# A change to a kernel

A Trainium2 kernel in raw Bass. Each change is traced through the code before it is run; then its result is given, and at the end why.

## The inputs

From the reference program:

~~~python
D_MODEL = 1024
BATCH = 1
SEQ = 128
DEPTH = 2
DEC_BATCH = 1
DEC_SEQ = 512
PAST_LEN = 128
GRID_W = 64
N_MIXERS = 2
N_DA = (DEPTH + 1) // 2
N_ML = DEPTH // 2
DA_HEADS = 8
DA_DK = 64
DA_DV = 2 * DA_DK
DA_QK = DA_HEADS * 2 * DA_DK
DA_V = DA_HEADS * DA_DV
ML_HEADS = 4
ML_DK = D_MODEL // 2 // ML_HEADS
ML_DV = D_MODEL // ML_HEADS
ML_QK = ML_HEADS * ML_DK
ML_V = ML_HEADS * ML_DV
ML_GATES = 2 * 2 * ML_HEADS
ML_IN = 2 * ML_QK + 2 * ML_V + ML_GATES
ML_CHUNK = 64
CONV_W = 3
D_FF = 2816
Q_BLOCK = 128
ROPE_THETA = 10000.0
ALPHA = (2 * DEPTH) ** 0.25
BETA = (8 * DEPTH) ** -0.25
EPS = 1e-5
kernel_name = 'hybrid_diffattn_mlstm_dit_step'
~~~

The reference program's inputs, by name, type and shape:

~~~text
x_prompt: float32 [1, 128, 1024]
x_sample: float32 [1, 512, 1024]
c: float32 [1, 1024]
cache_k: float32 [1, 1, 128, 8, 2, 64]
cache_v: float32 [1, 1, 128, 8, 128]
state_C: float32 [1, 1, 2, 4, 128, 256]
state_n: float32 [1, 1, 2, 4, 128]
state_m: float32 [1, 1, 2, 4]
c_ctx: float32 [1024]
ada_w: float32 [2, 1024, 6144]
ada_b: float32 [2, 6144]
ln_g: float32 [2, 2, 1024]
ln_b: float32 [2, 2, 1024]
da_w_qkv: float32 [1, 1024, 3072]
da_lam: float32 [1, 4, 64]
da_subln: float32 [1, 128]
da_w_o: float32 [1, 1024, 1024]
ml_w_in: float32 [1, 1024, 3088]
ml_conv_w: float32 [1, 3, 1024]
ml_conv_b: float32 [1, 1024]
ml_b_gate: float32 [1, 16]
ml_norm_w: float32 [1, 4, 256]
ml_w_out: float32 [1, 1024, 1024]
ffn_w_up: float32 [2, 1024, 5632]
ffn_conv_w: float32 [2, 3, 5632]
ffn_conv_b: float32 [2, 5632]
ffn_w_down: float32 [2, 2816, 1024]
~~~

## The kernel

This version passes the check below. Parts that the changes do not touch are left out, as marked.

~~~python
import math
from contextlib import ExitStack
import numpy as np
import concourse.bass as bass
from concourse import mybir
F32 = mybir.dt.float32
F32R = mybir.dt.float32r
ALU = mybir.AluOpType
ACT = mybir.ActivationFunctionType
AX = mybir.AxisListType
P = 128
D = 1024
KT = D // P
CTX, LAT = 128, 512
PAST = 128
C0, L0 = 1, CTX + 2
TP = 644
# ... lines 18 to 21 left out
DA_HEADS, DK = 8, 64
ML_HEADS, MDK, MDV = 4, 128, 256
GRID_W = 64
DEPTH = 2
ALPHA = (2 * DEPTH) ** 0.25
EPS = 1e-5
LAM_INIT = 0.8 - 0.6 * math.exp(-0.3 * 0)
QSCALE = DK ** -0.5
KSCALE = MDK ** -0.5
# ... lines 31 to 37 stand in the diff
V_FCW = V_LNB + DEPTH * 2 * KT
V_FCB = V_FCW + DEPTH * 2 * 3 * 2 * GH
V_MCW = V_FCB + DEPTH * 2 * 2 * GH
V_MCB = V_MCW + 3 * KT
V_SUB = V_MCB + KT
V_MNW = V_SUB + 1
V_N0 = V_MNW + KT
V_M0 = V_N0 + 2 * ML_HEADS
V_BG = V_M0 + 2 * ML_HEADS
V_LAM = V_BG + 16
V_COND = V_LAM + 4 * DK
NV = V_COND + 2 * KT
# ... lines 50 to 61 left out
SPANS = ((C0, C0 + CTX, 0), (L0, L0 + LAT, 1))
def _turn_uses():
# ... lines 64 to 76 left out
    return {u: n for n, u in enumerate(order)}
# ... lines 78 to 82 left out
def _ml_uses():
# ... lines 84 to 97 left out
    return {u: n for n, u in enumerate(order)}
# ... lines 99 to 104 left out
ML_ORDER = [at for _, at in sorted((_ml_unit(what, h), 6 * h + c) for h in range(ML_HEADS)
                                   for c, what in enumerate(("q", "k", "v0", "v1", "o0", "o1")))]
GCOL = ((0, 4), (32, 12), (64, 0), (96, 8))
def hybrid_step(nc, a, o):
    ctx = ExitStack()
    with ctx:
        def sb(name, shape, dt=F32, scope=ctx):
            return scope.enter_context(nc.sbuf_tensor(name, shape, dt))
        def ps(name, shape, scope=ctx):
            return scope.enter_context(nc.psum_tensor(name, shape, F32))
        def sem(name):
            return ctx.enter_context(nc.semaphore(name))
        X = sb("X", [P, KT, TP])
        Hh = sb("Hh", [P, KT, TP], F32R)
        Hl = sb("Hl", [P, KT, TP], F32R)
# ... lines 120 to 122 left out
        vec = sb("vec", [P, NV])
        ident = sb("ident", [P, P])
        ones = sb("ones", [P, P])
        mean_w = sb("mean_w", [P, P])
        cond = sb("cond", [P, KT, 2])
        mods = sb("mods", [P, DEPTH * NMOD, 2])
        la = sb("la", [P, KT, 2])
        lb = sb("lb", [P, KT, 2])
# ... lines 131 to 138 left out
        h32 = [h32t[:, k, :] for k in range(2)]
        with ExitStack() as s:
            Gh = sb("Gh", [P, GH, TP], F32R, s)
            Gl = sb("Gl", [P, GH, TP], F32R, s)
            fus = [sb(f"fus{k}", [P, TP + 2], F32, s) for k in range(2)]
            fcv = [sb(f"fcv{k}", [P, TP], F32, s) for k in range(2)]
            fsg = sb("fsg", [P, TP], F32, s)
            fpr = sb("fpr", [P, TP], F32, s)
# ... lines 147 to 156 stand in the diff
            v32 = sb("v32", [P, TP], F32, s)
            Qh = [sb(f"Qh{k}", [P, TP], F32R, s) for k in range(2)]
            Ql = [sb(f"Ql{k}", [P, TP], F32R, s) for k in range(2)]
            KW = TP - 2 + PAST
            Kh = [sb(f"Kh{k}", [P, KW], F32R, s) for k in range(2)]
            Kl = [sb(f"Kl{k}", [P, KW], F32R, s) for k in range(2)]
            Vh = [sb(f"Vh{k}", [P, 6, P], F32R, s) for k in range(2)]
            Vl = [sb(f"Vl{k}", [P, 6, P], F32R, s) for k in range(2)]
# ... lines 165 to 208 left out
                wgl = sb("wgl", [P, KT, GROWS], F32R, g)
            hO = sb("hO", [P, 2, TP], F32, s)
            sig = sb("sig", [P, 2, TP], F32, s)
            hOt = [hO[:, k, :] for k in range(2)]
            gr = [O32m[0:GR, k, :] for k in range(6)]
        pj = [ps(f"pj{k}", [P, 2, 512]) for k in range(1)]
        with ExitStack() as s:
            pj.append(ps("pj1", [P, 2, 512], s))
# ... lines 217 to 223 stand in the diff
            psS = ps("psS", [P, 3 * 512], s)
            psT = ps("psT", [P, 2, 512], s)
            psO = ps("psO", [P, 512], s)
        with ExitStack() as s:
            mS = ps("mS", [P, 2, 512], s)
            mT = ps("mT", [P, 2, 512], s)
            mO = ps("mO", [P, 2, 512], s)
        vec_in, xin, const_in, perm_in, rope_in, ckv_in = (
            sem(n) for n in ("vec_in", "xin", "const_in", "perm_in", "rope_in", "ckv_in"))
        w_landed = [sem(f"w_landed{k}") for k in range(2)]
        w_hi, w_lo = sem("w_hi"), sem("w_lo")
        tile_done = sem("tile_done")
# ... lines 236 to 247 stand in the diff
            sem(n) for n in ("sx_ready", "mu_done", "musq_ready", "sq_ready", "ss_ready", "va_done", "var_ready", "rstd_ready",
                             "rstd_psum", "xn_ready"))
        conv_ready, silu_ready, prod_ready, g_hi, g_ready = (
            sem(n) for n in ("conv_ready", "silu_ready", "prod_ready", "g_hi", "g_ready"))
        out_done, y_ready = sem("out_done"), sem("y_ready")
        lam_prod, lam_exp = sem("lam_prod"), sem("lam_exp")
        sc_done, nmax_ready, exp_ready, att_ready = (sem(n) for n in ("sc_done", "nmax_ready", "exp_ready", "att_ready"))
        t_full, t_free = sem("t_full"), sem("t_free")
        at_hi = sem("at_hi")
        roped, qk_hi, qk_ready, v_hi = (sem(n) for n in ("roped", "qk_hi", "qk_ready", "v_hi"))
        kv_out = [sem("k_out"), sem("v_out")]
        ck_split, sc_part = sem("ck_split"), sem("sc_part")
        ckc_hi = sem("ckc_hi")
        o_full, o_free, osq_ready, onorm, rms_ready = (
            sem(n) for n in ("o_full", "o_free", "osq_ready", "onorm", "rms_ready"))
        (wg_in, wg_clear, tri_in, wgh_ready, wg_ready, g_done, g_copied, ax_ready, ln_ready, lf_ready, a_ready, gm_ready, gx_ready,
         gq_ready, ab_ready, mt_full, mt_free, ms_done, ma_ready, mk_ready, me_ready, mat_hi, mo_full, mo_free,
         msq_ready, mrstd, mconv, msilu, mq_hi, ml_split, mc_hi, c0_in, c0_split, mv_full, mv_hi, mv_lo, c_out, mout_done, sig_ready) = (
            sem(n) for n in (
# ... lines 267 to 273 left out
        def loop(eng, n, body):
            with eng.Fori(0, n) as i:
                body(i)
        @block.sync
        def _(sp):
            sp.dma_start(vec[:, :], a["vecs"]).then_inc(vec_in, 16)
            sp.dma_start(ident[:, :], a["mats"][:, 0]).then_inc(const_in, 16)
            def load(src, pair, k, width, first=False):
                if not first:
                    sp.wait_ge(w_lo, 2 * pair + k - 1)
                sp.dma_start(wraw[k][:, 0:width], src).then_inc(w_landed[k], 16)
            def load_mod():
                w = a["w_ada"]
                for u in range(AS):
                    sp.dma_start(awr[u][:, :, :].rearrange("p a n -> p (a n)"), w[u]).then_inc(aw_landed[u], 16)
# ... lines 289 to 295 stand in the diff
            def load_run(w, base, n, width, at=0):
                def body(i):
                    for k in range(2):
                        load(w[bass.ds(2 * i + k + at, 1)].rearrange("a p n -> p (a n)"), base // 2 + i, k, width)
                loop(sp, n // 2, body)
            load_mod()
            sp.dma_start(perm[:, :], a["mats"][:, 1]).then_inc(perm_in, 16)
            sp.dma_start(rope[:, :, :], a["rope"]).then_inc(rope_in, 16)
# ... lines 304 to 313 left out
            sp.dma_start(wgf[:, :, :], a["w_gate"]).then_inc(wg_in, 16)
            sp.dma_start(trm[:, :, :], a["mats"][:, 4:6]).then_inc(tri_in, 16)
            for v, at in enumerate(ML_ORDER):
# ... lines 317 to 319 left out
            sp.dma_start(o["state_n"], nst[:, :, :].rearrange("p d h -> p (d h)")).then_inc(out_done, 16)
            for d in range(2):
                sp.dma_start(o["state_m"][4 * d:4 * d + 4].rearrange("(a c) -> a c", c=1), mst[32 * d:32 * d + 4, :]).then_inc(out_done, 16)
            for j in range(KT):
                sp.wait_ge(y_ready, j + 1)
                sp.dma_start(o["yT"][:, j], X[:, j, :]).then_inc(out_done, 16)
            sp.wait_ge(out_done, 16 * (KT + 3))
            for w in range(2):
                sp.wait_ge(kv_out[w], 16 * DA_HEADS)
            sp.wait_ge(c_out, 32 * ML_HEADS)
        @block.gpsimd
        def _(pool):
            nc.gpsimd.memset(ones[:, :], 1.0)
            nc.gpsimd.memset(mean_w[:, :], 1.0 / D).then_inc(ones_ready, 1)
            def split_run(base, n, width):
                def body(i):
                    for k in range(2):
                        pool.wait_ge(w_hi, base + 2 * i + k + 1)
                        nc.gpsimd.tensor_tensor(wlo[k][:, 0:width], wraw[k][:, 0:width],
                                                whi[k][:, 0:width].bitcast(F32), ALU.subtract).then_inc(w_lo, 1)
# ... lines 340 to 349 left out
            def output_lo(src, h_inst):
                def body(j):
                    pool.wait_ge(h_hi, KT * h_inst + j + 1)
                    lo, x, hi = (t[:, bass.ds(j, 1), :].rearrange("p a t -> p (a t)") for t in (Hl, src, Hh))
                    nc.gpsimd.tensor_tensor(lo, x, hi.bitcast(F32), ALU.subtract).then_inc(o_ready, 1)
                loop(pool, KT, body)
            def out_split(base, n, width, first):
                for i in range(first, KT):
                    k = i % 2
                    pool.wait_ge(w_hi, base + i + 1)
                    nc.gpsimd.tensor_tensor(wlo[k][:, 0:width], wraw[k][:, 0:width],
                                            whi[k][:, 0:width].bitcast(F32), ALU.subtract).then_inc(w_lo, 1)
# ... lines 362 to 365 left out
            def add_square(n, j):
                pool.wait_ge(sq_ready, KT * n + j + 1)
                if j == 1:
                    if n:
                        pool.wait_ge(va_done, n)
                    nc.gpsimd.tensor_tensor(ss[:, :], sqj[0][:, :], sqj[1][:, :], ALU.add).then_inc(ss_ready, 1)
                else:
                    pool.wait_ge(ss_ready, ADDS * n + j - 1)
                    nc.gpsimd.tensor_tensor(ss[:, :], ss[:, :], sqj[j % 2][:, :], ALU.add).then_inc(ss_ready, 1)
            def h_lo(inst):
                for j in range(KT):
                    pool.wait_ge(h_hi, KT * inst + j + 1)
                    nc.gpsimd.tensor_tensor(Hl[:, j, :], h32[j % 2][:, :], Hh[:, j, :].bitcast(F32), ALU.subtract).then_inc(h_ready, 1)
            def residual(j):
                nc.gpsimd.tensor_scalar(X[:, j, :], X[:, j, :], xa[:, j:j + 1], xb[:, j:j + 1], ALU.mult,
                                        ALU.add).then_inc(x_ready, 1)
            def split_one(v, width):
                pool.wait_ge(w_hi, v + 1)
                nc.gpsimd.tensor_tensor(wlo[v % 2][:, 0:width], wraw[v % 2][:, 0:width],
                                        whi[v % 2][:, 0:width].bitcast(F32), ALU.subtract).then_inc(w_lo, 1)
# ... lines 386 to 403 left out
        def _(pe):
            mm = nc.tensor.matmul
            def tile(pair, k, ks, n_k=KT, src=None, pairs=1, read=None):
                v = 2 * pair + k
                hi, lo = src or (Hh, Hl)
                out = pj[k if pairs == 2 else 0]
                if ks[0] == 0:
                    pe.wait_ge(w_lo, v + 1)
                    if read is None and (not isinstance(v, int) or v > 0):
# ... lines 413 to 415 left out
                for j in ks:
                    wh, wl = whi[k][:, j * P:(j + 1) * P], wlo[k][:, j * P:(j + 1) * P]
                    for n, (w, x) in enumerate(((wh, hi), (wh, lo), (wl, hi))):
                        for c in range(2):
                            last = mm(out[:, c, 0:HALF], w, x[:, j, c * HALF:(c + 1) * HALF],
                                      start=(j == 0 and n == 0), stop=(j == n_k - 1 and n == 2))
                if ks[-1] == n_k - 1:
                    last.then_inc(tile_done, 1)
            FULL = range(KT)
            def first_pair(pair, n_k, ready, base, src=None, reads=((), ())):
                for j in range(n_k):
                    pe.wait_ge(ready, base + j + 1)
                    for k in range(2):
# ... lines 429 to 434 stand in the diff
                        at = 4 * n + q
                        if isinstance(n, int):
# ... lines 437 to 443 stand in the diff
                        n = 2 * i + c
                        if not isinstance(i, int) or i > 0:
# ... lines 446 to 456 stand in the diff
                for i in range(3):
                    body(i)
                with pe.Fori(3, NA) as i:
                    body(i)
                turn_rows(2 * NA - 1, 1)
            def layer_norm_stats(n):
                pe.wait_ge(sx_ready, LAST * (n + 1))
                if n:
                    pe.wait_ge(rstd_psum, n)
                for c in range(2):
                    mm(st_mu[:, c, 0:HALF], mean_w[:, :], sx[:, c * HALF:(c + 1) * HALF], start=True, stop=False)
                pe.wait_ge(ss_ready, ADDS * (n + 1))
                for c in range(2):
                    mm(st_va[:, c, 0:HALF], mean_w[:, :], ss[:, c * HALF:(c + 1) * HALF], start=True, stop=False)
                pe.wait_ge(pj_added, 2 + KT * (RUNS[n] + 1))
                for c in range(2):
                    last = mm(st_mu[:, c, 0:HALF], mean_w[:, :], X[:, LAST, c * HALF:(c + 1) * HALF], start=False, stop=True)
                last.then_inc(mu_done, 1)
                pe.wait_ge(sq_ready, KT * (n + 1))
                for c in range(2):
                    last = mm(st_va[:, c, 0:HALF], mean_w[:, :], sqj[LAST % 2][:, c * HALF:(c + 1) * HALF], start=False, stop=True)
                last.then_inc(va_done, 1)
            def ffn(layer, base, h_inst):
                for half in range(2):
# ... lines 481 to 486 left out
                    if half == 0:
                        first_pair(b // 2, KT, h_ready, KT * h_inst)
                    else:
                        up(0)
                    with pe.Fori(1, GH) as i:
# ... lines 492 to 500 left out
                    with pe.Fori(1, KT // 2) as i:
                        down(i)
            pe.wait_ge(ones_ready, 1)
            modulation()
            def qkv(v, ks):
                tile(v // 2, v % 2, ks)
            def scores(h, st):
# ... lines 508 to 517 left out
                for at, k0, k1, m in spans:
# ... lines 519 to 521 left out
                    for n, (q, kk) in enumerate(((Qh, Kh), (Qh, Kl), (Ql, Kh))):
                        last = mm(psS[:, at:at + k1 - k0], q[par][r, q0:q0 + P], kk[par][r, k0:k1],
# ... lines 524 to 530 left out
            def turn(h, st):
# ... lines 532 to 534 left out
                for c in range(1 if st == 0 else 5):
                    last = nc.tensor.transpose(psT[:, :, :].rearrange("p a b -> p (a b)")[:, c * P:(c + 1) * P],
                                               pr[idx % 2][:, 0, c * P:(c + 1) * P], ident[:, :])
                last.then_inc(t_full, 1)
            def swap(which, n):
                pe.wait_ge(pj_copied, 3 * n + (1 if which == "q" else 2))
                t_wait(USE[which, n])
                src = h32[0] if which == "q" else h32[1]
                mm(psT[:, 0, :], perm[:, :], src[:, L0:L0 + LAT], start=True, stop=True).then_inc(t_full, 1)
            def values_ctx(h):
# ... lines 545 to 548 left out
                for n, (v_, t_) in enumerate(((Vh, Aph), (Vh, Apl), (Vl, Aph))):
                    last = mm(psO[:, 0:CTX], v_[par][:, 5, :], t_[:, :], start=(n == 0), stop=(n == 2))
                last.then_inc(o_full, 1)
            def values_lat(h):
# ... lines 553 to 555 left out
                for c in range(5):
                    for n, (v_, t_) in enumerate(((Vh, Ah), (Vh, Al), (Vl, Ah))):
                        last = mm(psO[:, :], v_[par][:, c, :], t_[:, c, :], start=(c == 0 and n == 0),
                                  stop=(c == 4 and n == 2))
                last.then_inc(o_full, 1)
            def rms(h):
                pe.wait_ge(osq_ready, h + 1)
                t_wait(USE["r", h])
                for c in range(2):
                    last = mm(psT[:, c, 0:HALF], ones[:, :], ss[:, c * HALF:(c + 1) * HALF], start=True, stop=True)
                last.then_inc(t_full, 1)
            def turn_v(h):
                pe.wait_ge(pj_copied, 3 * h + 3)
                t_wait(USE["v", h])
                for c in range(5):
                    col = L0 + c * P if c < 4 else C0
                    last = nc.tensor.transpose(psT[:, :, :].rearrange("p a b -> p (a b)")[:, c * P:(c + 1) * P],
                                               v32[:, col:col + P], ident[:, :])
# ... lines 574 to 629 left out
            pe.wait_ge(h_ready, KT)
# ... lines 631 to 672 left out
            def rows(h, d):
# ... lines 674 to 678 left out
                mm(flatT[:, LAT:LAT + P], pick_h, Ar[r, C0:C0 + CTX], start=True, stop=True).then_inc(mt_full, 1)
            def gate_tables():
# ... lines 681 to 687 left out
                nc.tensor.transpose(flatT[:, 64 * G_WS:64 * G_WS + GR], gr[1][:, C0:C0 + CTX], ident[0:GR, 0:GR]).then_inc(mt_full, 1)
# ... lines 689 to 717 left out
            def m_turn_k(h):
                m_wait(("k", h))
                nc.tensor.transpose(flatT[:, 0:P], h32[1][:, C0:C0 + CTX], ident[:, :]).then_inc(mt_full, 1)
            def m_values(h, part):
                pe.wait_ge(mt_free, MUSE["t", 5 * h + 2 * part] + 1)
# ... lines 723 to 726 left out
                if h + part > 0:
                    pe.wait_ge(mo_free, 3 * h + part)
# ... lines 729 to 753 left out
            def m_square_sum(h):
                pe.wait_ge(msq_ready, h + 1)
                m_wait(("s", h))
                for c in range(2):
                    for w, sq in enumerate((ss[:, c * HALF:(c + 1) * HALF], rs[:, c, :])):
                        last = mm(mT[:, c, 0:HALF], ones[:, :], sq, start=(w == 0), stop=(w == 1))
# ... lines 760 to 836 left out
            for j in range(KT):
                pe.wait_ge(h_ready, KT * 2 + j + 1)
# ... lines 839 to 850 left out
        def _(act):
            fn = nc.scalar.activation
            def split(pair, k, width=D, guard=True):
# ... lines 854 to 856 left out
                nc.scalar.copy(whi[k][:, 0:width], wraw[k][:, 0:width]).then_inc(w_hi, 1)
            def evac(pair, k, dst, pairs=1):
                act.wait_ge(tile_done, 2 * pair + k + 1)
                nc.scalar.copy(dst.rearrange("p (a b) -> p a b", a=2), pj[k if pairs == 2 else 0][:, :, 0:HALF]
                               ).then_inc(pj_copied, 1)
            def h_build(inst, n):
                for j in range(KT):
                    act.wait_ge(xn_ready, KT * n + j + 1)
                    if j >= 2:
                        act.wait_ge(h_ready, KT * (n + 1) + j - 1)
                    for t0, t1, m in SPANS:
                        fn(h32[j % 2][:, t0:t1], X[:, j, t0:t1], ACT.Identity, scale=la[:, j, m:m + 1], bias=lb[:, j, m:m + 1])
                    for t0, t1, m in SPANS:
                        last = fn(Hh[:, j, t0:t1], X[:, j, t0:t1], ACT.Identity, scale=la[:, j, m:m + 1], bias=lb[:, j, m:m + 1])
                    last.then_inc(h_hi, 1)
            def square(n, j):
# ... lines 873 to 875 left out
                fn(sqj[j % 2][:, :], X[:, j, :], ACT.Square).then_inc(sq_ready, 1)
            def layer_norm(n):
                nc.scalar.preload_act_table_set("natural_log_exp_and_others")
                act.wait_ge(mu_done, n + 1)
                fn(rs[:, :, :], st_mu[:, :, 0:HALF], ACT.Square).then_inc(musq_ready, 1)
                act.wait_ge(var_ready, n + 1)
                fn(rs[:, :, :].rearrange("p a b -> p (a b)"), sx[:, 0:TP], ACT.Ln)
                act.drain()
                fn(rs[:, :, :], rs[:, :, :], ACT.Exp, scale=-0.5).then_inc(rstd_ready, 1)
                act.drain()
                nc.scalar.copy(st_va[:, :, 0:HALF], rs[:, :, :]).then_inc(rstd_psum, 1)
# ... lines 887 to 901 left out
            def ffn(layer, base, last=False):
                for half in range(2):
                    b = base + half * (2 * GH + KT)
                    cnt = (2 * layer + half) * GH
                    def body(i, width=D):
                        if not isinstance(i, int) or cnt + i > 0:
# ... lines 908 to 913 left out
                        fn(fsg[:, :], fcv[0][:, :], ACT.Silu).then_inc(silu_ready, 1)
                        act.wait_ge(prod_ready, cnt + i + 1)
                        g = Gh[:, bass.ds(i, 1), :].rearrange("p a t -> p (a t)") if not isinstance(i, int) else Gh[:, i, :]
                        nc.scalar.copy(g, fpr[:, :]).then_inc(g_hi, 1)
                    body(0)
                    with act.Fori(1, GH - 1) as i:
                        body(i)
                    body(GH - 1, WMAX)
                    b += 2 * GH
                    if half:
                        acc_tiles(b, 2 * layer + 1, WMAX, 0 if last else D)
# ... lines 925 to 955 stand in the diff
                    act.wait_ge(ck_split, h)
                act.dma_start(ckv[:, 0, :], a["cache_kT"][h]).then_inc(ckv_in, 16)
                act.dma_start(ckv[:, 1, :], a["cache_v"][h]).then_inc(ckv_in, 16)
            def exps(h, st):
                idx = 5 * h + st
                act.wait_ge(nmax_ready, idx + 1)
                w = CTX if st == 0 else LAT + PAST
                for m in range(2):
                    last = fn(pr[idx % 2][:, m, 0:w], psS[:, 640 * m:640 * m + w], ACT.Exp, bias=sm[:, 2 + m:3 + m],
                              scale=QSCALE, accum_out=sm[:, 4 + m:5 + m])
                last.then_inc(exp_ready, 1)
            def turned(h, st):
                act.wait_ge(t_full, USE["t", 5 * h + st] + 1)
                if st == 0:
                    nc.scalar.copy(Aph[:, :], psT[:, 0, 0:CTX]).then_inc(at_hi, 1)
                else:
                    i = QT[st]
                    nc.scalar.copy(Ah[:, :, i * P:(i + 1) * P], psT[:, :, :].rearrange("p a b -> p (a b)")[:, 0:5 * P].rearrange(
# ... lines 974 to 976 left out
            def copy_q(n):
                if n > 0:
                    act.wait_ge(qk_ready, 2 * n - 1)
                evac(3 * n // 2, 3 * n % 2, h32[0][:, :])
# ... lines 981 to 990 left out
            def q_hi(n):
                act.wait_ge(roped, 2 * n + 1)
                nc.scalar.copy(Qh[n % 2][:, :], h32[0][:, :]).then_inc(qk_hi, 1)
            def cache_hi(n):
                act.wait_ge(ckv_in, 32 * (n + 1))
                nc.scalar.copy(Kh[n % 2][:, L0 + LAT:KW], ckv[:, 0, :])
                nc.scalar.copy(Vh[n % 2][:, 4, :], ckv[:, 1, :]).then_inc(ckc_hi, 1)
            def k_hi(n):
                act.wait_ge(roped, 2 * n + 2)
                nc.scalar.copy(Kh[n % 2][:, 0:L0 + LAT], h32[1][:, 0:L0 + LAT]).then_inc(qk_hi, 1)
            def values_hi(h):
                act.wait_ge(t_full, USE["v", h] + 1)
                t = psT[:, :, :].rearrange("p a b -> p (a b)")[:, 0:5 * P].rearrange("p (c q) -> p c q", c=5)
                nc.scalar.copy(Vh[h % 2][:, 0:4, :], t[:, 0:4, :])
                nc.scalar.copy(Vh[h % 2][:, 5, :], t[:, 4, :]).then_inc(v_hi, 1)
            def output_hi(src, done, tiles, per=1):
                for j in tiles:
                    act.wait_ge(done, j // per + 1)
                    nc.scalar.copy(Hh[:, j, :], src[:, j, :]).then_inc(h_hi, 1)
            def o_out(h, span, w):
                act.wait_ge(o_full, 2 * h + w + 1)
                nc.scalar.copy(O32[:, h, span[0]:span[1]], psO[:, 0:span[1] - span[0]]).then_inc(o_free, 1)
            def o_square(h):
                act.drain()
                fn(ss[:, :], O32[:, h, :], ACT.Square).then_inc(osq_ready, 1)
            def rms(h):
                act.wait_ge(t_full, USE["r", h] + 1)
                fn(rs[:, :, :], psT[:, :, 0:HALF], ACT.Ln, scale=1.0 / P, bias=EPS).then_inc(t_free, 1)
                act.drain()
                fn(rs[:, :, :], rs[:, :, :], ACT.Exp, scale=-0.5).then_inc(rms_ready, 1)
            def head(h):
# ... lines 1022 to 1041 left out
                if nxt:
                    load_cache(h + 1)
                    copy_kv(h + 1, 0, h32[1])
# ... lines 1045 to 1067 left out
            fn(lam[:, 2:4], lam[:, 0:2], ACT.Exp).then_inc(lam_exp, 1)
# ... lines 1069 to 1073 left out
            copy_kv(0, 0, h32[1])
# ... lines 1075 to 1093 left out
            for r, c in GCOL:
                last = nc.scalar.copy(wgh[:, :, r:r + 4], wgf[:, :, c:c + 4])
# ... lines 1096 to 1099 left out
            fn(gr[0], mS[0:GR, :, 0:HALF], ACT.Identity, bias=gbias[0:GR, :])
            fn(gr[1], mS[64:64 + GR, :, 0:HALF], ACT.Identity, bias=gbias[64:64 + GR, :]).then_inc(g_copied, 1)
# ... lines 1102 to 1109 left out
            def m_exps(h, st):
# ... lines 1111 to 1116 left out
                for d in range(2):
                    bias = gq[:, G_MAX + i, d, h:h + 1]
# ... lines 1119 to 1125 left out
            def m_ab(h, d):
                act.wait_ge(mt_full, MUSE["a", 2 * h + d] + 1)
                nc.scalar.copy(ab[:, d, :], flat[:, d * P:d * P + 3 * P]).then_inc(ab_ready, 1)
            def m_turned(h, st):
                i = QT[st]
                act.wait_ge(mt_full, MUSE["t", 5 * h + st] + 1)
                if i == 4:
                    nc.scalar.copy(mAph[:, :], flat[:, 0:P]).then_inc(mat_hi, 1)
                else:
                    c = (i % 2) * P
                    nc.scalar.copy(mAh[:, :, c:c + P], flat[:, 0:6 * P].rearrange("p (c q) -> p c q", c=6)).then_inc(mat_hi, 1)
            def m_out(h, part):
                act.wait_ge(mo_full, 3 * h + part + 1)
                if part == 0 and h > 0:
                    act.wait_ge(mout_done, h)
                at, w = (C0, P) if part == 0 else (L0 + (part - 1) * 2 * P, 2 * P)
                nc.scalar.copy(hO[:, :, at:at + w], mO[:, :, 0:w]).then_inc(mo_free, 1)
            def m_silu(h, w):
                act.wait_ge(mconv, 2 * h + w + 1)
                fn(h32[w][:, :], h32[w][:, :], ACT.Silu).then_inc(msilu, 1)
            def m_q_hi(h):
# ... lines 1147 to 1149 left out
                nc.scalar.copy(mQh[:, :], h32[0][:, :]).then_inc(mq_hi, 1)
            def m_k_hi(h):
                n0 = vec[:, V_N0:V_N0 + 2 * ML_HEADS].rearrange("p (d h) -> p d h", d=2)[:, :, h]
                act.wait_ge(msilu, 2 * h + 2)
                nc.scalar.copy(mKh[:, 0:TP - 2], h32[1][:, 0:TP - 2])
                nc.scalar.copy(mKh[:, TP - 2 + P:TP + P], n0).then_inc(mq_hi, 1)
            def m_v_hi(h, w):
                act.wait_ge(mv_full, 2 * h + w + 1)
                t = mO[:, :, :].rearrange("p a b -> p (a b)")[:, 0:5 * P].rearrange("p (c q) -> p c q", c=5)
                nc.scalar.copy(vc[:, w * P:(w + 1) * P], t[:, 4, :])
                nc.scalar.copy(mVh[:, :, w * P:(w + 1) * P], t).then_inc(mv_hi, 1)
            def m_load_c(h):
                act.dma_start(c0[:, :, :], a["state_C"][:, h]).then_inc(c0_in, 16)
            def m_c_hi(h):
                act.wait_ge(c0_in, 16 * (h + 1))
                nc.scalar.copy(mCh[:, :, :], c0[:, :, :]).then_inc(mc_hi, 1)
            def m_states(h):
                act.wait_ge(mt_full, MUSE["n", h] + 1)
                act.wait_ge(c0_split, h + 1)
                nc.scalar.copy(nst[:, :, h:h + 1], mT[:, :, MDV:MDV + 1])
                nc.scalar.copy(cst[:, :, :], mT[:, :, 0:MDV]).then_inc(mt_free, 1)
# ... lines 1171 to 1173 left out
            def m_squares(h):
                act.wait_ge(mt_free, MUSE["c", h] + 1)
                fn(ss[:, :], hO[:, 0, :], ACT.Square)
                fn(rs[:, :, :].rearrange("p a b -> p (a b)"), hO[:, 1, :], ACT.Square).then_inc(msq_ready, 1)
            def m_rstd(h):
                act.wait_ge(mt_full, MUSE["s", h] + 1)
                fn(rs[:, :, :], mT[:, :, 0:HALF], ACT.Ln, scale=1.0 / MDV, bias=EPS).then_inc(mt_free, 1)
                act.drain()
                fn(rs[:, :, :], rs[:, :, :], ACT.Exp, scale=-0.5).then_inc(mrstd, 1)
            def m_sigmoid(t):
                act.drain()
                fn(t, t, ACT.Sigmoid).then_inc(sig_ready, 1)
                table()
            def m_head(h):
                prev, last = h > 0, h + 1 == ML_HEADS
                def early(w):
                    if last:
                        mevac(f"o{w}", h, h32[w][:, :])
# ... lines 1192 to 1194 left out
                if prev:
                    m_ab(h, 0)
                    act.wait_ge(mk_ready, h + 1)
                    mevac("v0", h, h32[0][:, :])
# ... lines 1199 to 1203 left out
                    mevac("v1", h, h32[1][:, :])
# ... lines 1205 to 1260 left out
            def gate_exps():
                act.wait_ge(gm_ready, 1)
                m0 = gm0[0:GR, :]
                fn(gr[4][:, L0:TP], gr[3][:, L0:TP], ACT.Exp, scale=-1.0, bias=m0)
                fn(gr[4][:, 0:L0], gr[3][:, 0:L0], ACT.Exp, scale=-1.0)
                fn(gr[5], gr[5], ACT.Exp, scale=-1.0)
                fn(gr[1][:, C0:C0 + CTX], Ar[0:GR, C0:C0 + CTX], ACT.Exp, bias=gnb[0:GR, :]).then_inc(gx_ready, 1)
            mevac("q", 0, sx[:, 1:TP + 1])
            act.wait_ge(ax_ready, 1)
            fn(gr[2], gr[2], ACT.Exp, scale=-1.0)
            act.drain()
            fn(gr[2], gr[2], ACT.Ln, bias=1.0).then_inc(ln_ready, 1)
# ... lines 1273 to 1290 left out
            for j in range(KT):
                act.wait_ge(xn_ready, KT * 3 + j + 1)
                fn(X[:, j, :], X[:, j, :], ACT.Identity, scale=xa[:, j:j + 1], bias=xb[:, j:j + 1]).then_inc(y_ready, 1)
        @block.vector
        def _(dve):
            tt, ts, stt = nc.vector.tensor_tensor, nc.vector.tensor_scalar, nc.vector.scalar_tensor_tensor
            def col(i, n=1):
                return vec[:, bass.ds(i, n)] if not isinstance(i, int) else vec[:, i:i + n]
            def add_bias(pm, t0, t1):
                b = vec[:, V_ADAB + t0:V_ADAB + t1]
                tt(mods[:, t0:t1, :], pm[:, t0:t1, :], b[:, :, None].to_broadcast([P, t1 - t0, 2]), ALU.add)
                dve.drain()
            def copy_rows(n, slot):
                dve.wait_ge(aw_used, KT // 2 * (n + 1))
# ... lines 1305 to 1322 stand in the diff
            def coefficients(ln, shift=None, scale=None):
                at = (2 * ln[0] + ln[1]) * KT
                g, b = vec[:, V_LNG + at:V_LNG + at + KT], vec[:, V_LNB + at:V_LNB + at + KT]
                if shift is None:
                    ts(xa[:, :], g, 1.0, None, ALU.mult)
                    ts(xb[:, :], b, 1.0, None, ALU.mult)
                    dve.drain()
                    return
                ts(xa[:, :], g, ALPHA, None, ALU.mult)
                ts(xb[:, :], b, ALPHA, None, ALU.mult)
                ts(la[:, :, :], scale, 1.0, None, ALU.add)
                dve.drain()
                tt(lb[:, :, :], la[:, :, :], b[:, :, None].to_broadcast([P, KT, 2]), ALU.mult)
                dve.drain()
                tt(lb[:, :, :], lb[:, :, :], shift, ALU.add)
                tt(la[:, :, :], la[:, :, :], g[:, :, None].to_broadcast([P, KT, 2]), ALU.mult)
# ... lines 1339 to 1343 left out
            def gated(base, gate, acc):
                if acc:
                    nc.vector.memset(sx[:, :], 0.0)
                    for k in range(2):
                        clear_pads(h32[k])
                    dve.drain()
                def tile(j, k):
                    dve.wait_ge(tile_done, base + j + 1)
                    for bank, c0, c1, at, m in PIECES:
                        x = X[:, bass.ds(j, 1), at:at + c1 - c0].rearrange("p a t -> p (a t)")
                        gt = mods[:, bass.ds(gate + j, 1), m]
                        last = stt(out=x, in0=pj[k][:, bank, c0:c1], scalar=gt, in1=x, op0=ALU.mult, op1=ALU.add)
# ... lines 1356 to 1363 left out
                for j in range(KT):
                    tile(j, j % 2)
                    if j < LAST:
                        dve.drain()
                        tt(sx[:, 0:TP], sx[:, 0:TP], X[:, j, :], ALU.add).then_inc(sx_ready, 1)
                        dve.drain()
            def layer_norm(n):
# ... lines 1371 to 1373 left out
                stt(out=sx2, in0=rs[:, :, :], scalar=-1.0, in1=st_va[:, :, 0:HALF], op0=ALU.mult, op1=ALU.add)
                dve.drain()
                ts(sx[:, 0:TP], sx[:, 0:TP], 0.0, EPS, ALU.max, ALU.add).then_inc(var_ready, 1)
# ... lines 1377 to 1379 left out
                for j in range(KT):
                    x = X[:, j, :].rearrange("p (a b) -> p a b", a=2)
                    tt(x, x, st_va[:, :, 0:HALF], ALU.mult)
                    dve.drain()
                    tt(x, x, st_mu[:, :, 0:HALF], ALU.subtract).then_inc(xn_ready, 1)
            def ffn(layer, base):
# ... lines 1386 to 1389 left out
                for half in range(2):
# ... lines 1391 to 1395 left out
                    def body(i):
                        for k in range(2):
# ... lines 1398 to 1400 left out
                            ts(c[:, :], f[:, 1:TP + 1], tap[1], col(b0 + 2 * i + k), ALU.mult, ALU.add)
                            dve.drain()
                            stt(out=c[:, :], in0=f[:, 0:TP], scalar=tap[0], in1=c[:, :], op0=ALU.mult, op1=ALU.add)
                            dve.drain()
                            stt(out=c[:, :], in0=f[:, 2:TP + 2], scalar=tap[2], in1=c[:, :], op0=ALU.mult,
                                op1=ALU.add).then_inc(conv_ready, 1)
# ... lines 1407 to 1411 left out
                        gh, gl = (g[:, bass.ds(i, 1), :].rearrange("p a t -> p (a t)") for g in (Gh, Gl))
                        tt(gl, fpr[:, :], gh.bitcast(F32), ALU.subtract).then_inc(g_ready, 1)
                    loop(dve, GH, body)
                    if half == 0:
                        dve.wait_ge(x_ready, KT * (2 * layer + 1))
                    if half:
                        if layer == 0:
                            coefficients((0, 1), mod(1, 0), mod(1, 1))
                        else:
                            coefficients((1, 1))
                    gated(b + 2 * GH, layer * NMOD + 5 * KT, half == 1)
# ... lines 1423 to 1443 stand in the diff
            lv = vec[:, V_LAM:V_LAM + 4 * DK].rearrange("p (a b) -> p a b", a=4)
            tt(lamp[:, :, :], lv[:, 0:4:2, :], lv[:, 1:4:2, :], ALU.mult)
            dve.drain()
            nc.vector.tensor_reduce(lam[:, 0:2], lamp[:, :, :], AX.X, ALU.add).then_inc(lam_prod, 1)
            ts(lam[:, 6:7], vec[:, V_SUB:V_SUB + 1], 1.0 - LAM_INIT, None, ALU.mult)
            for j in range(KT):
                clear_pads(O32[:, j, :])
            dve.wait_ge(lam_exp, 1)
            stt(out=lam[:, 4:5], in0=lam[:, 3:4], scalar=-LAM_INIT, in1=lam[:, 2:3], op0=ALU.add, op1=ALU.subtract)
            dve.drain()
            def nmax(h, st):
# ... lines 1455 to 1457 left out
                nc.vector.tensor_reduce(sm[:, 0:2], s_, AX.X, ALU.max)
                dve.drain()
                ts(sm[:, 2:4], sm[:, 0:2], -QSCALE, None, ALU.mult).then_inc(nmax_ready, 1)
            def combine(h, st):
# ... lines 1462 to 1470 left out
                stt(out=p_[:, 0, 0:w], in0=p_[:, 1, 0:w], scalar=sm[:, 8:9], in1=p_[:, 0, 0:w], op0=ALU.mult,
                    op1=ALU.add).then_inc(att_ready, 1)
            def turned(h, st):
                dve.wait_ge(at_hi, 5 * h + st + 1)
                if st == 0:
                    tt(Apl[:, :], psT[:, 0, 0:CTX], Aph[:, :].bitcast(F32), ALU.subtract).then_inc(t_free, 1)
                else:
                    i = QT[st]
                    t = psT[:, :, :].rearrange("p a b -> p (a b)")[:, 0:5 * P].rearrange("p (c q) -> p c q", c=5)
                    tt(Al[:, :, i * P:(i + 1) * P], t, Ah[:, :, i * P:(i + 1) * P].bitcast(F32), ALU.subtract).then_inc(t_free, 1)
            def rotate(which, n):
                src = h32[0] if which == "q" else h32[1]
# ... lines 1483 to 1487 left out
                tt(x, x, sx[:, 0:LAT], ALU.add).then_inc(roped, 1)
                dve.drain()
            def q_lo(n):
                dve.wait_ge(qk_hi, 2 * n + 1)
                tt(Ql[n % 2][:, :], h32[0][:, :], Qh[n % 2][:, :].bitcast(F32), ALU.subtract).then_inc(qk_ready, 1)
            def k_lo(n):
                par = n % 2
                dve.wait_ge(ckc_hi, n + 1)
                tt(Kl[par][:, L0 + LAT:KW], ckv[:, 0, :], Kh[par][:, L0 + LAT:KW].bitcast(F32), ALU.subtract)
                tt(Vl[par][:, 4, :], ckv[:, 1, :], Vh[par][:, 4, :].bitcast(F32), ALU.subtract).then_inc(ck_split, 1)
                dve.wait_ge(qk_hi, 2 * n + 2)
                tt(Kl[par][:, 0:L0 + LAT], h32[1][:, 0:L0 + LAT], Kh[par][:, 0:L0 + LAT].bitcast(F32),
                   ALU.subtract).then_inc(qk_ready, 1)
            def values_lo(n):
# ... lines 1502 to 1504 left out
                tt(Vl[par][:, 0:4, :], t[:, 0:4, :], Vh[par][:, 0:4, :].bitcast(F32), ALU.subtract)
                tt(Vl[par][:, 5, :], t[:, 4, :], Vh[par][:, 5, :].bitcast(F32), ALU.subtract).then_inc(t_free, 1)
# ... lines 1507 to 1551 left out
            dve.wait_ge(x_scaled, KT)
# ... lines 1553 to 1557 left out
            def gate_columns():
# ... lines 1559 to 1562 left out
                for r, c in GCOL:
                    stt(out=gtmp[r:r + 4, :], in0=vec[r:r + 4, V_BG + c:V_BG + c + 4], scalar=1.0, in1=ident[r:r + 4, r:r + 4],
                        op0=ALU.mult, op1=ALU.mult, accum_out=gbias[r:r + 4, :])
                dve.drain()
                for d in range(2):
                    r, c = 32 * d, V_M0 + ML_HEADS * d
                    stt(out=gtmp[r:r + 4, :], in0=vec[r:r + 4, c:c + 4], scalar=1.0, in1=ident[r:r + 4, r:r + 4],
# ... lines 1570 to 1577 left out
            for r, c in GCOL:
                last = tt(wgl[:, :, r:r + 4], wgf[:, :, c:c + 4], wgh[:, :, r:r + 4].bitcast(F32), ALU.subtract)
# ... lines 1580 to 1586 left out
            ts(mKh[:, TP - 2:TP - 2 + P], ident[:, :], 1.0, None, ALU.mult)
            ts(mKl[:, TP - 2:TP - 2 + P], ident[:, :], 0.0, None, ALU.mult)
# ... lines 1589 to 1593 left out
            def gate_rows():
# ... lines 1595 to 1598 left out
                stt(out=gr[0], in0=gr[0], scalar=0.0, in1=gr[2], op0=ALU.min, op1=ALU.subtract)
# ... lines 1600 to 1604 left out
                for span in (lat, ctx_):
                    scan(b[:, span], ones_.to_broadcast([GR, span.stop - span.start]), gr[0][:, span], 0.0, ALU.mult, ALU.add)
# ... lines 1607 to 1611 left out
                tt(Ar[0:GR, :], gr[1], b, ALU.subtract).then_inc(a_ready, 1)
# ... lines 1613 to 1637 left out
            def m_mask(h, d):
# ... lines 1639 to 1642 left out
                tt(am[:, d, :].rearrange("p (i k) -> p i k", i=5), t, trm[:, d, None, :].to_broadcast([P, 5, P]),
                   ALU.add).then_inc(mt_free, 1)
            def m_combine(h, st):
# ... lines 1646 to 1679 left out
                stt(out=mA[:, d0:d0 + P], in0=mW[:, 1, d0:d0 + P], scalar=mdn[:, 7:8], in1=mA[:, d0:d0 + P], op0=ALU.mult,
                    op1=ALU.add).then_inc(ma_ready, 1)
            def m_turned(h, st):
                i = QT[st]
                dve.wait_ge(mat_hi, 5 * h + st + 1)
                if i == 4:
                    tt(mApl[:, :], flat[:, 0:P], mAph[:, :].bitcast(F32), ALU.subtract).then_inc(mt_free, 1)
                else:
                    c = (i % 2) * P
                    tt(mAl[:, :, c:c + P], flat[:, 0:6 * P].rearrange("p (c q) -> p c q", c=6),
                       mAh[:, :, c:c + P].bitcast(F32), ALU.subtract).then_inc(mt_free, 1)
            def m_conv(h, w):
# ... lines 1692 to 1702 left out
                stt(out=c[:, :], in0=sx[:, 2:TP + 2], scalar=tap[2], in1=c[:, :], op0=ALU.mult,
                    op1=ALU.add).then_inc(mconv, 1)
# ... lines 1705 to 1707 left out
            def m_k_lo(h):
# ... lines 1709 to 1711 left out
                tt(mKl[:, 0:TP - 2], h32[1][:, 0:TP - 2], mKh[:, 0:TP - 2].bitcast(F32), ALU.subtract).then_inc(mk_ready, 1)
            def m_v_lo(h, w):
                dve.wait_ge(mv_hi, 2 * h + w + 1)
                t = mO[:, :, :].rearrange("p a b -> p (a b)")[:, 0:5 * P].rearrange("p (c q) -> p c q", c=5)
                tt(mVl[:, :, w * P:(w + 1) * P], t, mVh[:, :, w * P:(w + 1) * P].bitcast(F32), ALU.subtract).then_inc(mv_lo, 1)
            def m_c_lo(h):
                dve.wait_ge(mc_hi, h + 1)
                tt(mCl[:, :, :], c0[:, :, :], mCh[:, :, :].bitcast(F32), ALU.subtract).then_inc(c0_split, 1)
# ... lines 1720 to 1818 left out
def _layout(x):
# ... lines 1820 to 1825 left out
    pick = lambda v, h: cols(v)[:, order[h]]
    fcw, fcb = x["ffn_conv_w"], x["ffn_conv_b"]
    rows = lambda v: np.broadcast_to(v.reshape(1, -1), (P, v.size))
    vec = [cols(x["ada_b"])] + [cols(x["ln_g"]), cols(x["ln_b"])]
# ... lines 1830 to 1872 left out
~~~

## The check

Each version is built for the chip and then run in the instruction-level simulator with its race detector on. The run must end, and the outputs must be finite and agree with the reference within bounds. A version can fail by a data race, a semaphore race, a deadlock, NaN or inf, wrong values, a read of memory that it has not written, or a refusal by the build. The simulator fills memory that was never written with NaN and refuses most reads of bytes that still belong to an earlier tile. The race detector takes semaphore waits and drains, with what follows from them, as order. Queue order serves between TensorE's matmuls and transposes, except in the row-tile case below; on another engine it does not order a compute instruction's write after an earlier compute instruction's read, whatever the distance. It also counts as data races, when nothing orders them, two engines on one PSUM bank and 32-partition quadrant, reads included; two matmuls from different row tiles of one tiling mode into one bank and quadrant; and two Pool instructions in which different Q7 cores both read or both write the same 16 partitions, the cores being counted from each operand's start partition. A wait on an engine's compute instruction covers its earlier compute instructions. Most reads of SBUF or PSUM bytes last written under another tensor's name are refused, padding included.

## Change 1, to the kernel above

~~~diff
--- before.py
+++ after.py
@@ -31,7 +31,7 @@
 NMOD = 6 * KT
 AS = KT
 NA = DEPTH * NMOD // AS
-BUILD = 3
+ROWS = 98
 V_ADAB = 0
 V_LNG = V_ADAB + DEPTH * NMOD
 V_LNB = V_LNG + DEPTH * 2 * KT
@@ -147,10 +147,7 @@
             sqj = [sb(f"sqj{k}", [P, TP], F32, s) for k in range(2)]
         with ExitStack() as s:
             awr = [sb(f"awr{k}", [P, 2, 512], F32, s) for k in range(AS)]
-            ahi = [sb(f"ahi{k}", [P, 2, 512], F32R, s) for k in range(AS // 2)]
-            alo = [sb(f"alo{k}", [P, 2, 512], F32R, s) for k in range(AS // 2)]
-            arow = [sb(f"arow{k}", [4, 512], F32, s) for k in range(2)]
-            condr = sb("condr", [P, KT, 4], F32R, s)
+            arow = [sb(f"arow{k}", [ROWS, 512], F32, s) for k in range(2)]
             pick = sb("pick", [P, 2], F32, s)
         with ExitStack() as s:
             O32 = sb("O32", [P, KT, TP], F32, s)
@@ -217,7 +214,7 @@
             st_mu = ps("st_mu", [P, 2, 512], s)
             st_va = ps("st_va", [P, 2, 512], s)
         with ExitStack() as s:
-            prow = [ps(f"prow{k}", [4, 512], s) for k in range(2)]
+            prow = [ps(f"prow{k}", [ROWS, 512], s) for k in range(2)]
             pmod0 = ps("pmod0", [P, 2 * KT, 2], s)
             pmod1 = ps("pmod1", [P, DEPTH * NMOD, 2], s)
         with ExitStack() as s:
@@ -236,12 +233,10 @@
         pj_copied = sem("pj_copied")
         pj_added = sem("pj_added")
         aw_landed = [sem(f"aw_landed{k}") for k in range(AS)]
-        aw_hi = sem("aw_hi")
-        aw_lo = sem("aw_lo")
         coef_ready, x_scaled = sem("coef_ready"), sem("x_scaled")
         aw_used = sem("aw_used")
         row_copied, row_turned = sem("row_copied"), sem("row_turned")
-        cond_hi, cond_ready, ones_ready = sem("cond_hi"), sem("cond_ready"), sem("ones_ready")
+        cond_ready, rows_clear, ones_ready = sem("cond_ready"), sem("rows_clear"), sem("ones_ready")
         h32_ready, h_hi, h_ready = sem("h32_ready"), sem("h_hi"), sem("h_ready")
         o_ready, x_ready = sem("o_ready"), sem("x_ready")
         sx_ready, mu_done, musq_ready, sq_ready, ss_ready, va_done, var_ready, rstd_ready, rstd_psum, xn_ready = (
@@ -289,7 +284,7 @@
                 sp.dma_start(X[:, :, :], a["xT"]).then_inc(xin, 16)
                 def body(i):
                     for k in range(AS):
-                        sp.wait_ge(aw_lo, AS * i + k + 1)
+                        sp.wait_ge(aw_used, AS * i + k + 1)
                         sp.dma_start(awr[k][:, :, :].rearrange("p a n -> p (a n)"), w[bass.ds(AS * i + AS + k, 1)].rearrange(
                             "a p n -> p (a n)")).then_inc(aw_landed[k], 16)
                 loop(sp, NA - 1, body)
@@ -429,6 +424,7 @@
                         tile(pair, k, [j], n_k, src, pairs=2, read=reads[k])
             def modulation():
                 pe.wait_ge(cond_ready, 1)
+                pe.wait_ge(rows_clear, 1)
                 def turn_rows(n, slot):
                     pe.wait_ge(row_copied, n + 1)
                     for q in range(4):
@@ -437,7 +433,7 @@
                             out = (pmod0 if at < 2 * KT else pmod1)[:, at, :]
                         else:
                             out = pmod1[:, bass.ds(at, 1), :].rearrange("p a b -> p (a b)")
-                        last = mm(out, arow[slot][:, q * P:(q + 1) * P], pick[0:4, :], start=True, stop=True)
+                        last = mm(out, arow[slot][:, q * P:(q + 1) * P], pick[0:ROWS, :], start=True, stop=True)
                     last.then_inc(row_turned, 1)
                 def body(i):
                     for c in range(2):
@@ -446,11 +442,10 @@
                             pe.wait_ge(row_copied, n - 1)
                         for kp in range(KT // 2):
                             k = KT // 2 * c + kp
-                            pe.wait_ge(aw_lo, AS * i + k + 1)
+                            pe.wait_ge(aw_landed[k], 16 * (i + 1))
                             for r in range(2):
-                                for part, w in enumerate((ahi[k % 4], alo[k % 4])):
-                                    last = mm(prow[c][:, :], condr[:, 2 * kp + r, :], w[:, r, :],
-                                              start=(kp + r + part == 0), stop=(kp == KT // 2 - 1 and r + part == 2))
+                                g = 32 * ((2 * kp + r) % 4)
+                                last = mm(prow[c][g:g + 2, :], cond[:, 2 * kp + r, :], awr[k][:, r, :], start=(kp < 2), stop=(kp >= 2))
                             last.then_inc(aw_used, 1)
                         if not isinstance(i, int) or n > 0:
                             turn_rows(n - 1, 1 - c)
@@ -925,31 +920,19 @@
                     else:
                         out_tiles(b, WMAX)
             act.wait_ge(vec_in, 16)
-            fn(cond[:, :, :].rearrange("p a b -> p (a b)"), vec[:, V_COND:V_COND + 2 * KT], ACT.Silu)
-            act.drain()
-            nc.scalar.copy(condr[:, :, 0:2], cond[:, :, :]).then_inc(cond_hi, 1)
-            def modulation(i, build=False):
-                for k in range(AS):
-                    act.wait_ge(aw_landed[k], 16 * (i + 1))
-                    if not isinstance(i, int) or AS * i + k >= 4:
-                        act.wait_ge(aw_used, AS * i + k - 3)
-                    nc.scalar.copy(ahi[k % 4][:, :, :], awr[k][:, :, :]).then_inc(aw_hi, 1)
-                    if build and k == 1:
-                        x, hh = (t[:, bass.ds(i - BUILD, 1), :].rearrange("p a t -> p (a t)") for t in (X, Hh))
-                        act.wait_ge(h_ready, i - BUILD)
-                        for t0, t1, m in SPANS:
-                            fn(h32[0][:, t0:t1], x[:, t0:t1], ACT.Identity, scale=la[:, bass.ds(i - BUILD, 1), m],
-                               bias=lb[:, bass.ds(i - BUILD, 1), m])
-                        act.drain()
-                        nc.scalar.copy(hh, h32[0][:, :]).then_inc(h_hi, 1)
-                    if build and k == 4:
-                        fn(x, x, ACT.Copy, scale=ALPHA).then_inc(x_scaled, 1)
-            for i in range(BUILD):
-                modulation(i)
+            fn(cond[:, :, :].rearrange("p a b -> p (a b)"), vec[:, V_COND:V_COND + 2 * KT], ACT.Silu).then_inc(cond_ready, 1)
+            def build(j):
+                x, hh = X[:, j, :], Hh[:, j, :]
+                if j:
+                    act.wait_ge(h_ready, j)
+                for t0, t1, m in SPANS:
+                    fn(h32[0][:, t0:t1], x[:, t0:t1], ACT.Identity, scale=la[:, j, m:m + 1], bias=lb[:, j, m:m + 1])
+                act.drain()
+                nc.scalar.copy(hh, h32[0][:, :]).then_inc(h_hi, 1)
+                fn(x, x, ACT.Copy, scale=ALPHA).then_inc(x_scaled, 1)
             act.wait_ge(coef_ready, 1)
-            with act.Fori(BUILD, BUILD + KT) as i:
-                modulation(i, build=True)
-            modulation(NA - 1)
+            for j in range(KT):
+                build(j)
             split(0, 0, guard=False)
             def load_cache(h):
                 if h > 0:
@@ -1305,18 +1288,9 @@
                 if not isinstance(n, int) or n > 1:
                     dve.wait_ge(row_turned, n - 1)
                 nc.vector.tensor_copy(arow[slot][:, :], prow[slot][:, :]).then_inc(row_copied, 1)
-            def modulation(i, build=False):
-                for k in range(AS):
-                    dve.wait_ge(aw_hi, AS * i + k + 1)
-                    tt(alo[k % 4][:, :, :], awr[k][:, :, :], ahi[k % 4][:, :, :].bitcast(F32), ALU.subtract).then_inc(aw_lo, 1)
-                    if k == 3:
-                        if not isinstance(i, int) or i > 0:
-                            copy_rows(2 * i - 1, 1)
-                        if build:
-                            hl, hh = (h[:, bass.ds(i - BUILD, 1), :].rearrange("p a t -> p (a t)") for h in (Hl, Hh))
-                            dve.wait_ge(h_hi, i - (BUILD - 1))
-                            tt(hl, h32[0][:, :], hh.bitcast(F32), ALU.subtract).then_inc(h_ready, 1)
-                copy_rows(2 * i, 0)
+            def build_lo(j):
+                dve.wait_ge(h_hi, j + 1)
+                tt(Hl[:, j, :], h32[0][:, :], Hh[:, j, :].bitcast(F32), ALU.subtract).then_inc(h_ready, 1)
             def mod(layer, which):
                 at = layer * NMOD + which * KT
                 return mods[:, at:at + KT, :]
@@ -1423,21 +1397,27 @@
             nc.vector.memset(xa[:, :], 0.0).then_inc(pj_added, 1)
             nc.vector.memset(xb[:, :], 0.0).then_inc(pj_added, 1)
             dve.wait_ge(const_in, 16)
-            tt(pick[:, :], ident[:, 0:2], ident[:, 2:4], ALU.add)
-            dve.wait_ge(cond_hi, 1)
-            tt(condr[:, :, 2:4], cond[:, :, :], condr[:, :, 0:2].bitcast(F32), ALU.subtract).then_inc(cond_ready, 1)
+            tt(pick[:, :], ident[:, 0:2], ident[:, 32:34], ALU.add)
+            for k in range(2):
+                nc.vector.memset(prow[k][:, :], 0.0)
+            dve.drain()
+            tt(pick[:, :], pick[:, :], ident[:, 64:66], ALU.add)
+            dve.drain()
+            tt(pick[:, :], pick[:, :], ident[:, 96:98], ALU.add).then_inc(rows_clear, 1)
             clear_pads(h32[0])
-            for i in range(BUILD):
-                modulation(i)
+            for n in range(6):
+                copy_rows(n, n % 2)
             dve.wait_ge(row_turned, 2 * KT // 4)
             add_bias(pmod0, 0, 2 * KT)
             ts(la[:, :, :], mod(0, 1), 1.0, None, ALU.add)
             dve.wait_ge(xin, 16)
             ts(lb[:, :, :], mod(0, 0), 1.0, None, ALU.mult).then_inc(coef_ready, 1)
-            with dve.Fori(BUILD, BUILD + KT) as i:
-                modulation(i, build=True)
-            modulation(NA - 1)
-            copy_rows(2 * NA - 1, 1)
+            for j in range(KT):
+                build_lo(j)
+                for n in (6 + 2 * j, 7 + 2 * j):
+                    copy_rows(n, n % 2)
+            for n in range(6 + 2 * KT, 2 * NA):
+                copy_rows(n, n % 2)
             dve.wait_ge(row_turned, 2 * NA)
             add_bias(pmod1, 2 * KT, DEPTH * NMOD)
             dve.wait_ge(vec_in, 16)
~~~

### Trace

1. Hunks in order.
- `BUILD` goes, `ROWS = 98` arrives.
- SBUF: `ahi`, `alo`, `condr` go; `arow` grows from 4 to 98 partitions.
- PSUM: `prow` grows to 98 partitions, still 2 KiB each.
- Semaphores: `aw_hi`, `aw_lo`, `cond_hi` go; `rows_clear` is new.
- SP: the refill of `awr[k]` waits on `aw_used`.
- PE: fp32 matmuls from `cond` and `awr` into `prow[c][g:g+2, :]`; `turn_rows` contracts 98 rows.
- ACT: `modulation` becomes `build(j)` for j in 0..7.
- DVE: `build_lo(j)`, static `copy_rows`, new `pick`, memsets of `prow`.

2. Are the row groups right? For kp=0,1 the index 2kp+r is 0,1,2,3, so g = 0,32,64,96 with `start=(kp < 2)` true. For kp=2,3 the index is 4..7, g repeats, start is false and `stop=(kp >= 2)` is true. Each quadrant receives one clearing and one adding matmul. Could the start at g=32 wipe the sum at g=0? The Trainium skill's PSUM page makes the zero region the bank times the quadrants written, so groups in different quadrants of one bank are independent. All eight chunks of the contraction are covered.

3. Tile legality. K=128 uses all rows, M=2 starts at partition 0, 32, 64 or 96. These are column tiles, and different column tiles may use one bank at once; there is one row tile only, so the row-tile conflict does not arise. The moving operand has 512 fp32 columns, one bank. The dtype is plain F32 on both sides, as in the `mean_w` matmuls. No special rule for fp32 at column tile 96 is stated in the Trainium skill, which leaves some risk with the builder.

4. Rows 2..31, 34..63 and 66..95 of `prow`: who writes them before `tensor_copy(arow[slot][:, :], prow[slot][:, :])`? `nc.vector.memset(prow[k][:, :], 0.0)` does, under the right name. Matmuls set written bits there but leave data, so they stay zero. PE waits `rows_clear`, incremented by the third `pick` addition, after two drains behind the memsets. That orders the memsets before the first matmul.

5. `pick`: ident columns 0:2, 32:34, 64:66 and 96:98 are summed, giving ones at rows 32q+b in column b. `arow.T @ pick[0:98]` sums four quadrant rows per batch column. Row 97 is the last needed row, so 98 suffices. The three additions are separated by drains, and both SBUF inputs start at partition 0.

6. `awr` traffic. PE waits `aw_landed[k]` at 16*(i+1). `aw_used` rises once per kp in order 8i+k+1, k = 4c+kp. SP at i=0, k=0 waits 1 and refills slot 0; at i=10, k=7 it waits 88 and refills slot 7 for trip 11. PE is the only reader, so `aw_used` covers the read. One DMA per slot is in flight on each `aw_landed[k]`, so no count mixes.

7. Row pipeline. `copy_rows(n)` waits `aw_used` 4(n+1), and `row_turned` n-1 for n>1, which covers the PE read of the same `arow` slot by turn n-2. PE writes `prow[c]` for n after `row_copied` n-1, covering copy n-2. DVE reads one bank while PE fills the other. Copies number 0..5, then 6+2j and 7+2j to 21, then 22 and 23: 24 in all, matching `row_turned` 2*NA = 24.

8. Deadlock around the first stage? After six copies DVE waits `row_turned` 4. PE performs turn 3 during n=4 and needs only `row_copied` 4. PE at n=7 stalls in turn 6 for `row_copied` 7; DVE meanwhile passes `xin`, posts `coef_ready`, ACT posts `h_hi` 1, DVE runs `build_lo(0)` and copy 6. No cycle appears. At the end, j=7 waits `h_hi` 8, ACT supplies it after `h_ready` 7, and copies 22, 23 follow.

9. Build hazards. ACT reads x, drains, copies `h32[0]` to `Hh`, then writes x: the drain covers the write after the read. `build(j)` rewrites `h32[0]` after `h_ready` j, whose DVE instruction waited `h_hi` j, so both the ACT copy and the DVE read are finished. `la`, `lb` and the pads are covered by `coef_ready`.

10. Removed waits. `cond_hi` also told DVE that `vec` had landed. `add_bias(pmod0, ...)` now learns it through `row_turned`, PE's `cond_ready` wait and ACT's `vec_in` wait. PE used to learn of `const_in` from DVE; `rows_clear` carries that now.

11. ACT no longer follows the modulation, so it may reach `split(0, 0, guard=False)` while PE still reads `awr` and `arow`. Do its writes, or those of the cache loads, alias the scope? New extent: `awr` 32768 bytes, `arow` 4096 to 36864, plus `pick` 8 to 36872. By sizes alone, the attention scope starts with `O32` 20608, `v32` to 23184, `Qh`/`Ql` to 33488, `Kh[0]` to 36568, then `Kh[1]`, `Kl`, `Vh`, `Vl` to 58096. If `ckv` stands in that scope after `Vl`, it lies above 36872; its declaration is left out.

12. `cache_hi(0)` writes `Kh[0]` bytes near 36056..36568, inside `arow[1]`. Its first call is in left-out lines. Formerly those bytes were `ahi[0]`, still being read by PE at k=4 of trip 11 when ACT held only `aw_used` 92, so the older text needed some other order as well. The printed candidates are `lam_exp`, whose operand needs `lam_prod` from DVE after `row_turned` 24, and `evac`, which waits `tile_done`. Either would cover the `arow` reads too. The exact place remains unseen.

13. `split(0, 0)` writes `whi[0]`, whose declaration is left out; it serves the attention and FFN phases alike. SP already loaded `wraw` while the last `awr` transfers could be in flight.

14. Weighing. No fault is established. Riskiest are the 98-row `prow` copy, closed by the memsets and `rows_clear`, and the ACT run-ahead into the reused SBUF region, closed as far as printed by `lam_prod` or `tile_done`. The forecast is a pass, with remaining risk in left-out call sites and the builder's view of the interleaved quadrant groups.

Verdict before the run: it passes the check (chance of passing: 80 in 100).

### Result

The version passed the check. It also gave the right result on a Trainium2 chip.

## Why change 1 passed

A near version failed with a data race:

~~~text
RaceCondition: Single-core race (core 0)
READ(pick) without proper synchronization with prior op WRITE(pick) which is DVE instruction #3, but this READ is only synchronized with DVE instructions through #0.
Prior Instruction I-10141 : DVE TensorTensor wait:S[const_in]>=16 out=[dt.float32@pick_set:[[2, 128], [1, 2]]] in=[dt.float32@ident_set:[[128, 128], [1, 2]], dt.float32@ident_set+32:[[128, 128], [1, 2]]] op=AluOpType.add 
Current Instruction I-10144 : DVE TensorTensor out=[dt.float32@pick_set:[[2, 128], [1, 2]]] in=[dt.float32@pick_set:[[2, 128], [1, 2]], dt.float32@ident_set+64:[[128, 128], [1, 2]]] op=AluOpType.add 
~~~

From that version to this one:

~~~diff
--- before.py
+++ after.py
@@ -1401,4 +1401,5 @@
             for k in range(2):
                 nc.vector.memset(prow[k][:, :], 0.0)
+            dve.drain()
             tt(pick[:, :], pick[:, :], ident[:, 64:66], ALU.add)
             dve.drain()
~~~

The easiest place to break is the sum built in place in `pick`. DVE writes `ident[:, 0:2] + ident[:, 32:34]`, clears both `prow` banks, then reads `pick` back to add `ident[:, 64:66]`, and reads it again for `ident[:, 96:98]`. Every step is on one engine, so no semaphore stands between them.

The `dve.drain()` after the two memsets orders the first sum before the second addition. The next drain orders the second before the third. `rows_clear` on the last addition then hands both `pick` and the cleared rows to PE.

The near version lacks exactly that first drain. Its message names the pair: the write by I-10141 (`ident` and `ident+32`) and the read by I-10144 (`pick` and `ident+64`), with the reader synchronised only through DVE #0 while the write is #3.

The deciding rule comes from the check and the message: waits and drains count as order, DVE queue order does not. The Trainium skill's VectorE page also calls an unguarded read-after-write on that engine unsafe, but measured that one intervening DVE op removes the stale read. Two memsets intervene here, so the near version's effect on a chip is unclear and not run.

The trace in hindsight. The forecast was right. Step 5 decided it: "The three additions are separated by drains" is the line the near version lacks, though step 14 names other places as riskiest. 

The recounts hold: 24 copies, `aw_used` 88 for the last refill, 36872 bytes for the modulation scope, `Kh[0]` cache columns near 36056 to 36568.

Steps 11, 12 and 13 rested on left-out declarations and call sites. The pass settles that the checker finds no race from ACT running ahead, and that the builder accepts fp32 matmuls at column tile 96. The correct chip run supports the quadrant accumulation there too; which unseen wait orders the reuse of `arow[1]` stays unnamed.

To carry over. When one DVE assignment is turned into a sum accumulated in place, check for a drain or semaphore wait between each write and the next read. For this race detector, unrelated DVE memsets in between are not order.
